# A change to a kernel

A Trainium2 kernel in Tile. Each change is traced through the code before it is run; then its result is given, and at the end why.

## The inputs

From the reference program:

~~~python
D_MODEL = 1024
BATCH = 1
SEQ = 512
DEPTH = 2
N_META = 16
D_CONV = D_MODEL
CONV_WIDTH = 31
D_RWKV = D_MODEL
HEAD_SIZE = 64
N_RWKV_HEADS = D_RWKV // HEAD_SIZE
RANK_W = 64
RANK_A = 64
RANK_G = 128
D_FF = 2816
LN_EPS = 1e-5
GN_EPS = 64e-5
ALPHA = (2 * DEPTH) ** 0.25
BETA = (8 * DEPTH) ** -0.25
RWKV_COLS = 3 * D_RWKV + RANK_W + RANK_A + RANK_G
N_IN = 2 * D_CONV + RWKV_COLS + 2 * D_MODEL
kernel_name = "hybrid_conformer_rwkv7_macaron_deepnorm"
_drawn_inputs = setup_inputs
def setup_inputs(seed: int = 0) -> dict:
    key = jax.random.key(seed)
    ks = iter(jax.random.split(key, 40))
    nrm = lambda shape, s: jax.random.normal(next(ks), shape, jnp.float32) * s
    gain = lambda shape: 1.0 + nrm(shape, 0.02)
    D, F, Ld = D_MODEL, D_FF, DEPTH
    return {
        "x": nrm((BATCH, SEQ, D), 1.0),
        "meta_tokens": nrm((N_META, D), 1.0),
        "ln1_g": gain((Ld, D)), "ln1_b": nrm((Ld, D), 0.02),
        "ffn1_wg": nrm((Ld, D, F), D ** -0.5),
        "ffn1_wu": nrm((Ld, D, F), D ** -0.5),
        "ffn1_wd": nrm((Ld, F, D), F ** -0.5 * BETA),
        "w_in": nrm((Ld, D, N_IN), D ** -0.5),
        "time_mix": jax.random.uniform(next(ks), (Ld, RWKV_COLS), jnp.float32),
        "conv_w": nrm((Ld, CONV_WIDTH, D_CONV), CONV_WIDTH ** -0.5),
        "conv_b": nrm((Ld, D_CONV), 0.02),
        "conv_ln_g": gain((Ld, D_CONV)), "conv_ln_b": nrm((Ld, D_CONV), 0.02),
        "conv_wo": nrm((Ld, D_CONV, D), D_CONV ** -0.5),
        "w0": jax.random.uniform(next(ks), (Ld, D_RWKV), jnp.float32, -6.0, 1.0),
        "w_up": nrm((Ld, RANK_W, D_RWKV), 0.5 * RANK_W ** -0.5),
        "a0": nrm((Ld, D_RWKV), 0.1),
        "a_up": nrm((Ld, RANK_A, D_RWKV), RANK_A ** -0.5),
        "g_up": nrm((Ld, RANK_G, D_RWKV), RANK_G ** -0.5),
        "k_k": 0.85 + nrm((Ld, D_RWKV), 0.02),
        "k_a": gain((Ld, D_RWKV)),
        "r_k": nrm((Ld, N_RWKV_HEADS, HEAD_SIZE), 0.1),
        "lnx_g": gain((Ld, D_RWKV)), "lnx_b": nrm((Ld, D_RWKV), 0.02),
        "rwkv_wo": nrm((Ld, D_RWKV, D), D_RWKV ** -0.5),
        "w_out": nrm((Ld, D, D), D ** -0.5 * BETA),
        "ln2_g": gain((Ld, D)), "ln2_b": nrm((Ld, D), 0.02),
        "ffn2_wg": nrm((Ld, D, F), D ** -0.5),
        "ffn2_wu": nrm((Ld, D, F), D ** -0.5),
        "ffn2_wd": nrm((Ld, F, D), F ** -0.5 * BETA),
        "ln3_g": gain((Ld, D)), "ln3_b": nrm((Ld, D), 0.02),
    }
def setup_inputs(seed=0):
    import zlib
    import numpy as np
    out = dict(_drawn_inputs(seed))
    spreads = {}
    factors = {'conv_b': 8.0,
     'conv_ln_g': 8.0,
     'conv_ln_b': 8.0,
     'w_up': 8.0,
     'a0': 8.0,
     'k_k': 8.0,
     'k_a': 8.0,
     'lnx_g': 8.0,
     'lnx_b': 8.0}
    for name, (base, spread) in spreads.items():
        noise = np.random.default_rng([zlib.crc32(name.encode()), seed]).standard_normal(out[name].shape)
        drawn = base * np.exp(spread * noise) if base else spread * noise
        out[name] = __import__('jax').numpy.asarray(drawn.astype(out[name].dtype))
    for name, factor in factors.items():
        out[name] = (out[name] * factor).astype(out[name].dtype)
    return out
~~~

## The kernel

This version passes the check below. Parts that the changes do not touch are left out, as marked.

~~~python
from contextlib import ExitStack
import concourse.bass as bass
import concourse.tile as tile
from concourse import mybir
from concourse.masks import make_identity
F32 = mybir.dt.float32
F32R = mybir.dt.float32r
I32 = mybir.dt.int32
AF = mybir.ActivationFunctionType
ALU = mybir.AluOpType
AX = mybir.AxisListType
PSUM = bass.MemoryType.PSUM
DRAM = bass.MemoryType.DRAM
P = 128
D = 1024
KT = D // P
SEQ = 512
NM = 16
T = NM + SEQ
DEPTH = 2
F = 2816
FT = F // P
FH = FT // 2
TAPS = 31
HS = 64
C = 64
NCH = SEQ // C
LN_EPS = 1e-5
GN_EPS = 64e-5
ALPHA = (2 * DEPTH) ** 0.25
DECAY = 0.6065306597126334
REUSE = "tile"
WB = (2, 2)
XW = (2, 2)
XF = 4
TAIL = 3
JTAIL = 4
HEAD = 2
LOTS = (2, 2, 2, 1)
LOW = [(j, o) for o in range(8) for j in (0, 2)] + [(1, o) for o in range(8)]
NORMB = "ch"
GNACT = ()
POST_LATE = 0
SC_LATE = 50
CUTA = 1
CUTD = 1
CUTS = 2
CVL = 1
YQ = (3,)
JHEAD = 2
BONB = 1
SQ = 1
AEARLY = 0
AHEAD = (1, 2)
B4 = 4
TMP = 2
FILL = ((0, 0, 0, 0, 0, 0), 2, (0, 0, 0, 0, 0, 2), (5, 5, 7, 7), ((0, 0, 0, 0, 0, 1), (0, 0, 0, 0, 0, 0)))
CONV_LATE = 4000
CONV_CUT = 1
POST = 1
NEWTON = 1
LB = 4
START = (2, 0)
META = (1, 7)
VECS = ["ln1_g", "ln1_b", "conv_b", "conv_ln_g", "conv_ln_b", "w0", "a0", "k_k", "k_a",
        "r_k", "lnx_g", "lnx_b", "ln2_g", "ln2_b", "ln3_g", "ln3_b"]
class Trunk:
    def __init__(self, ctx, tc, ins, out):
        self.ctx, self.tc, self.nc, self.d, self.out = ctx, tc, tc.nc, ins, out
    def nosync(self, later, earlier):
        self.tc.add_manual_dep(
            later.ins, earlier.ins.name,
            mybir.DependencyInfo(mybir.DependencyClass.NoSync, mybir.DependencyReason.DATA),
            reason="psum accumulation group order")
    def split(self, x, hi, lo):
        self.nc.scalar.copy(hi, x)
        self.nc.vector.tensor_tensor(lo, x, hi.bitcast(F32), op=ALU.subtract)
    def wunit(self, *srcs, dst=None):
        srcs = [s if isinstance(s, tuple) else (slice(0, P), s) for s in srcs]
        kt = srcs[0][1].shape[1]
        raw = self.wp.tile([P, KT, P], F32, name="w_raw", bufs=WB[0])
        if dst is None:
            pool, bufs = self.wring[self.wi % len(self.wring)]
            self.wi += 1
            dst = [pool.tile([P, KT, P], F32R, name=x, bufs=bufs) for x in ("w_hi", "w_lo")]
# ... lines 86 to 89 left out
        for i in range(0, kt, n):
            k = slice(i, i + n)
            if self.cuts == 1 or not CUTA:
                continue
            self.nc.scalar.copy(hi[:, k], raw[:, k])
        if self.cuts == 1 or not CUTA:
            self.nc.scalar.copy(hi[:, :kt], raw[:, :kt])
        if not CUTD:
# ... lines 98 to 102 left out
    def ring(self, *pools):
        self.wring = [x for x in pools for _ in range(x[1])]
        self.wi = 0
    def stream(self, jobs, tail=0, before=None, ahead=None, between=None):
        def run(js):
            ws = [load() for load, mac, evac in js]
            if js is end and ahead is not None and AEARLY:
                ahead()
            for h in range(2):
                if h == 1 and js is end and between is not None:
                    if ahead is not None and not AEARLY:
                        ahead()
                    between()
# ... lines 116 to 121 left out
        for job in jobs[:len(jobs) - tail]:
            run([job])
        if before is not None:
            before()
        run(end)
    @staticmethod
    def together(products):
        for _ in zip(*products):
            pass
    def enter(self, name, **kw):
        pool = self.tc.tile_pool(name=name, bufs=1, reuse_waits=REUSE, **kw)
        return pool, pool.__enter__()
    @staticmethod
    def leave(pool):
        pool.__exit__(None, None, None)
    def mac1(self, pm, w, x, s, nk, xk=0, first=True, last=True):
        hi, lo = w
        xh, xl = x
        for k in range(nk):
            for j, (a, b) in enumerate(((hi, xh), (hi, xl), (lo, xh))):
                self.nc.tensor.matmul(pm, a[:, k, :], b[:, xk + k, s],
                                      start=first and k == 0 and j == 0,
                                      stop=last and k == nk - 1 and j == 2)
            yield
    def halves(self, x, t0, n):
        return x[:, t0:t0 + 2 * n].rearrange("p (h n) -> p h n", h=2)
    def mac(self, pm, w, x, t0, n, nk, wk=0, xk=0, first=True, last=True):
        hi, lo = w
        xh, xl = x
        nc = self.nc
        for k in range(nk):
            for j, (a, b) in enumerate(((hi, xh), (hi, xl), (lo, xh))):
                for h in range(2):
                    s = t0 + h * n
                    nc.tensor.matmul(
                        pm[:, h, :n], a[:, wk + k, :], b[:, xk + k, s:s + n],
                        start=first and k == 0 and j == 0,
                        stop=last and k == nk - 1 and j == 2)
    def setup(self):
        nc, tc, ctx = self.nc, self.tc, self.ctx
        cp = self.cp = ctx.enter_context(tc.tile_pool(name="const", bufs=1))
        self.lp = ctx.enter_context(tc.tile_pool(name="layer", bufs=2))
        self.wp = ctx.enter_context(tc.tile_pool(name="weights", bufs=3))
        self.w0 = (self.wp, WB[1])
        self.dp = ctx.enter_context(tc.tile_pool(name="scratch", bufs=1, space=DRAM))
        self.ident = cp.tile([P, P], F32, name="ident")
        make_identity(nc, self.ident)
        self.ones = cp.tile([P, P], F32, name="ones")
        nc.vector.memset(self.ones, 1.0 / D)
        self.bones = cp.tile([P, P], F32, name="bones")
# ... lines 172 to 174 left out
        self.msk = cp.tile([P, 2, C], F32, name="msk")
        nc.vector.memset(self.msk, 1.0)
        self.msk0 = cp.tile([NM, 2, NM], F32, name="msk0")
# ... lines 178 to 186 left out
        self.mskb = cp.tile([C, 3 * NM], F32, name="mskb")
# ... lines 188 to 192 left out
        self.smask = cp.tile([P, T], F32, name="smask")
# ... lines 194 to 196 left out
        self.eps = cp.tile([P, 1], F32, name="eps")
        nc.vector.memset(self.eps, LN_EPS)
        self.e1 = [cp.tile([P, T + 1], F32, name=f"e1_{i}") for i in range(2)]
# ... lines 200 to 202 left out
        self.xh = cp.tile([P, KT, T], F32R, name="xh")
        self.xl = cp.tile([P, KT, T], F32R, name="xl")
# ... lines 205 to 207 left out
        self.cuts = 1
    def fetch_x(self, h, room):
        y, ssum, sq = room
        y = y.rearrange("p k t -> p (k t)")
        rows = [(self.d["meta_tokens"], NM, sq())] if h == 0 else []
        rows += [(self.d["x"][0, i * P:(i + 1) * P, :], P, y[:, i * D:(i + 1) * D])
                 for i in (2 * h, 2 * h + 1)]
        tiles = []
        for src, n, t in rows:
            t = t[0:n, 0:D]
            self.nc.sync.dma_start(out=t, in_=src)
            tiles.append((t, n))
        return tiles
    def turn_x(self, h, tiles, mm):
        nc = self.nc
        a = h * (NM + 2 * P)
        for o in range(KT):
            ps, m = mm(), 0
            for t, n in tiles:
                nc.tensor.transpose(ps[:, m:m + n], t[:, o * P:(o + 1) * P], self.ident[:n, :n])
                m += n
            hi = self.xh[:, o, a:a + m]
            nc.scalar.copy(hi, ps[:, :m])
            nc.vector.tensor_tensor(self.xl[:, o, a:a + m], ps[:, :m], hi.bitcast(F32),
                                    op=ALU.subtract)
    def layer_vectors(self, l, room, mm):
# ... lines 234 to 244 left out
        vec = lp.tile([P, P], F32, name="vec")
# ... lines 246 to 249 left out
        tm = lp.tile([P, 26], F32, name="tm")
        nc.scalar.copy(tm, ps[:, P:P + 26])
        omtm = lp.tile([P, 26], F32, name="omtm")
# ... lines 253 to 257 left out
        cw = lp.tile([P, KT, TAPS], F32, name="cw")
        nc.scalar.mul(cw.rearrange("p o t -> p (o t)"), ps[:, :KT * TAPS], 0.5)
        v8 = lambda x: vec[:, VECS.index(x) * KT:(VECS.index(x) + 1) * KT]
        nkk = lp.tile([P, KT], F32, name="nkk")
        nc.vector.tensor_scalar_mul(nkk, v8("k_k"), -1.0)
        omka = lp.tile([P, KT], F32, name="omka")
        nc.vector.tensor_scalar(omka, v8("k_a"), -0.5, 1.0,
                                op0=ALU.mult, op1=ALU.add)
        half = lp.tile([P, 2, KT], F32, name="half")
# ... lines 267 to 269 left out
    def use_layer(self, l):
        self.vec, self.tm, self.omtm, self.cw, self.nkk, self.omka, self.half = self.layers[l]
    def v1(self, name, o, vec=None):
        i = VECS.index(name) * KT + o
        return (self.vec if vec is None else vec)[:, i:i + 1]
    def rsqrt(self, x, np_, n):
        nc = self.nc
        y, t = (self.mp.tile([P, 16], F32, name=f"rs{i}", bufs=2)[0:np_, 0:n] for i in range(2))
# ... lines 278 to 291 left out
    def layer_norm(self, h, y, ssum, t0, n, gname, bname, pool, st, dst, vec, silu=False):
# ... lines 293 to 298 left out
        for g in range(2):
# ... lines 300 to 302 left out
            sq = pool.tile([P, 4, 264], F32, name="ln_sq", bufs=2)
            nc.scalar.activation(sq[:, :, :n], yh[:, ks], AF.Square)
            sqs.append(sq)
        rstd = pool.tile([P, 264], F32, name="ln_rstd", bufs=2)
# ... lines 307 to 334 left out
    def add_sum(self, ssum, y, o, s):
        if o == 1:
            self.nc.vector.tensor_tensor(ssum[:, s], y[:, 0, s], y[:, 1, s], op=ALU.add)
        elif o > 1:
            self.nc.vector.tensor_tensor(ssum[:, s], ssum[:, s], y[:, o, s], op=ALU.add)
    def residual(self, y, o, s):
        for part in self.x:
            self.nc.vector.scalar_tensor_tensor(
                y[:, o, s], part[:, o, s].bitcast(F32), ALPHA, y[:, o, s],
                op0=ALU.mult, op1=ALU.add)
    def ffn(self, l, which, t0, n, gname, bname, pre, final=False, head=None, extra=()):
# ... lines 346 to 351 left out
        def mm(name="mm", bufs=6):
            return pp.tile([P, 512], F32, name=name, bufs=bufs)
        def st():
            return mm("st", 2)
        def up(fc, f):
            cs = slice(fc * P, (fc + 1) * P)
            def load():
                return self.wunit(wg[:, :, cs]), self.wunit(wu[:, :, cs])
            def mac(w, h):
                ps = mm(), mm()
                return ps, [self.mac1(ps[i][:, :n], w[i], self.x, tok[h], KT) for i in range(2)]
            def evac(h, ps):
                g = fp.tile([P, 264], F32, name="g", bufs=3)[:, :n]
                nc.scalar.activation(g, ps[0][:, :n], AF.Silu)
                nc.vector.tensor_tensor(g, g, ps[1][:, :n], op=ALU.mult)
                self.split(g, hh[:, f, tok[h]], hl[:, f, tok[h]])
# ... lines 368 to 371 left out
            def load():
                return [self.wunit(wd[:, fh * FH + a:fh * FH + b, cs]) for a, b in cuts]
            def mac(w, h):
                pd = mm()
                return pd, [self.mac1(pd[:, :n], wi, (hh, hl), tok[h], b - a, a, a == 0, b == FH)
                            for wi, (a, b) in zip(w, cuts)]
            def evac(h, pd):
                yv = y[:, o, tok[h]]
                if fh == 0:
                    nc.scalar.mul(yv, pd[:, :n], 0.5)
                    self.residual(y, o, tok[h])
                else:
                    nc.vector.scalar_tensor_tensor(yv, pd[:, :n], 0.5, yv,
                                                   op0=ALU.mult, op1=ALU.add)
                    self.add_sum(ssum, y, o, tok[h])
# ... lines 387 to 394 left out
        def room():
            nonlocal fpool, fp, y, ssum, hh, hl
            fpool, fp = self.enter(f"ffn{l}{which}")
            y = fp.tile([P, KT, T], F32, name="y")
            ssum = fp.tile([P, T], F32, name="ssum")
            hh, hl = (fp.tile([P, FH, T], F32R, name=x) for x in ("hh", "hl"))
            return y, ssum, lambda: fp.tile([P, 4, 264], F32, name="ln_sq", bufs=2).rearrange(
                "p k t -> p (k t)")
# ... lines 403 to 410 left out
        def heads(h):
            ps, products = zip(*(jobs[j][1](ws[j], h) for j in range(m)))
            self.together([x for xs in products for x in xs])
            return ps
# ... lines 415 to 427 left out
        def norm(h, st=st):
            yield from self.layer_norm(h, y, ssum, t0, n, gname, bname, fp, st,
                                       None if final else self.x, self.layers[l][0])
        def before():
            if which == 1:
                self.ring(self.w0, *self.wy)
        first = norm(0)
        self.stream(jobs[m:], TAIL, before,
                    lambda: self.fetch_ahead(l, which), lambda: next(first))
        next(first)
        def rest(st):
            norm1 = norm(1, st)
            next(norm1)
            yield
            next(norm1)
            self.leave(fpool)
            yield
        if not final:
            self.leave(ppool)
# ... lines 447 to 452 left out
    def more_weights(self, l, which):
        self.wypool, p = self.enter(f"wy{l}{which}")
        self.wy = [(p, XF)]
    def fetch_ahead(self, l, which):
        if which == 1:
            self.ring(*self.wx, self.w0)
            self.ahead = [self.load_in(c, l) for c in (40, 41, KT, 0)]
        elif l + 1 < DEPTH or which == 0:
            l, which = (l, 2) if which == 0 else (l + 1, 1)
            for j in range(AHEAD[which - 1]):
                self.ahead.append(tuple(
                    self.wunit(self.d[f"ffn{which}_{x}"][l].rearrange("(k p) c -> p k c", p=P)
                               [:, :, j * P:(j + 1) * P]) for x in ("wg", "wu")))
    def store(self, y, t0, n, pool, mm):
        nc = self.nc
        for i in range(SEQ // P):
            a = t0 + i * P
            ot = pool.tile([P, D], F32, name="ot", bufs=2)
            for g in range(2):
                ps = mm()
                for o in range(4):
                    nc.tensor.transpose(ps[:, o * P:(o + 1) * P], y[:, 4 * g + o, a:a + P],
                                        self.ident)
                (nc.vector.tensor_copy, nc.scalar.copy)[g](ot[:, g * 512:(g + 1) * 512], ps)
            nc.sync.dma_start(out=self.out[0, i * P:(i + 1) * P, :], in_=ot)
    def mixer(self, l, last, pre, more):
# ... lines 479 to 481 left out
        dram = lambda name, shape: self.dp.tile(shape, F32, name=f"{name}{l}")
# ... lines 483 to 487 left out
        self.ds, self.as_, self.ggs = dram("dscr", [D, T]), dram("ascr", [D, T]), dram("ggscr", [D, T])
        self.ms = dram("mscr", [4, NCH * 4, C, C])
        self.ms0 = dram("mscr0", [4, 4, NM, NM])
        self.xs0 = dram("xscr0", [4, 4, NM, NM])
        self.xd = dram("xdscr", [4, 2, P, NM, NM])
        ppool, self.pp = self.enter(f"mix_ps{l}", space=PSUM)
        pms = [self.mm() for _ in range(2)]
        self.glu0 = [self.sc() for _ in range(2)]
        first = [[pm[:, h, :T // 2] for h in range(2)] for pm in pms]
        first.append([pm[:, :T // 2] for pm in self.glu0])
        self.loaded = {0: self.ahead.pop()}
        pre = pre(lambda: self.sm("tr"))
        next(pre)
        for h in range(2):
            self.together([self.mac1(pm[h], w, self.x, slice(h * (T // 2), (h + 1) * (T // 2)), KT)
                           for w, pm in zip(self.ahead, first)])
            next(pre)
        self.ahead = []
        self.ring(self.w0)
        cpool, self.cvp = self.enter(f"conv{l}")
        self.cu = []
        for i in range(2):
            u = self.cvp.tile([P, TAPS - 1 + T], F32, name=f"cu{i}")
            nc.vector.memset(u[:, 0:TAPS - 1], 0.0)
            self.cu.append(u)
        mpool, self.mp = self.enter(f"mix{l}")
        fill = []
        for ct in range(KT):
            fill += [lambda ct=ct: self.glu_b(ct), lambda ct=ct: self.glu_a(ct)]
        fill += [lambda o=o: self.gate(o) for o in range(2 * KT)]
        def filler(n):
            for _ in range(min(n, len(fill))):
                fill.pop(0)()
        self.mixer_begin(pms, filler)
        def prep(q, fills):
            Q = {}
            for n, _ in zip(fills, self.prep(q, Q)):
                filler(n)
            return Q
        Q = prep(0, FILL[0])
        for c, _ in enumerate(self.scores(0, Q)):
            if c == META[0]:
                self.meta_inverse(0, Q)
        self.meta(0, Q)
        self.inverse(0, Q)
        filler(FILL[1])
        N = prep(1, FILL[2])
        post = iter(())
        self.cuts = CUTS
        for q in range(4):
            scores = self.scores(q + 1, N) if q < 3 else iter(())
            for c, _ in enumerate(self.scan(q, Q)):
                with self.tc.high_priority(offset=-SC_LATE):
                    next(scores, None)
                if c >= POST:
                    with self.tc.high_priority(offset=-POST_LATE):
                        next(post, None)
                if c == META[0] and q < 3:
                    self.meta_inverse(q + 1, N)
                if c == META[1] and q < 3:
                    self.meta(q + 1, N)
            for _ in scores:
                pass
            for _ in post:
                pass
            if q < 3:
                self.inverse(q + 1, N)
            post = self.post(q, Q)
            filler(FILL[3][q])
            Q, N = N, prep(q + 2, FILL[4][q]) if q < 2 else None
        filler(2 * KT + 2 * KT)
        for _ in post:
            pass
        self.cuts = 1
        self.leave(mpool)
        self.leave(ppool)
        self.leave(cpool)
        return self.mixer_end(more(l + 1))
    def mm(self):
        return self.pp.tile([P, 2, 512], F32, name="mm", bufs=2)
    def sc(self):
        return self.pp.tile([P, 512], F32, name="sc", bufs=2)
    def load_in(self, col, l=None):
        w = self.d["w_in"][self.l if l is None else l].rearrange("(k p) c -> p k c", p=P)
        return self.wunit(w[:, :, col * P:(col + 1) * P])
    def proj(self, col):
        w = self.loaded.pop(col) if col in self.loaded else self.load_in(col)
        pm = self.mm()
        self.mac(pm, w, self.x, 0, T // 2, KT)
        return pm
    def tv(self, x):
        return self.halves(x, 0, T // 2)
    def pv(self, pm):
        return pm[:, :, :T // 2]
    def token_mix(self, pm, i, out):
        nc = self.nc
        e = self.e1[self.e1i]
        self.e1i ^= 1
        nc.scalar.activation(self.halves(e, 1, T // 2), self.pv(pm), AF.Copy,
                             scale=self.tm[:, i:i + 1])
        nc.vector.scalar_tensor_tensor(self.tv(out), self.pv(pm), self.omtm[:, i:i + 1],
                                       self.tv(e[:, 0:T]), op0=ALU.mult, op1=ALU.add)
    def tmp(self, name="tmp", bufs=TMP, dt=F32):
        return self.mp.tile([P, T], dt, name=name, bufs=bufs)
    def mixer_begin(self, zs, filler):
        nc, mp, d = self.nc, self.mp, self.d
# ... lines 594 to 603 left out
        nc.vector.scalar_tensor_tensor(xg[1], z, 1.0, xg[0].bitcast(F32), op0=ALU.add,
                                       op1=ALU.subtract)
        filler(START[0])
        acts = (lambda o: (AF.Sigmoid, self.v1("w0", o), 1.0),
                lambda o: (AF.Tanh, self.half[:, 0, o:o + 1], 0.5))
        up = [(d["w_up"], slice(0, 64)), (d["a_up"], slice(64, P))]
        w = self.wunit(*((r, u[self.l].rearrange("r (o c) -> r o c", c=P)) for u, r in up))
        bank = [self.sc, lambda: self.sm("tr"), self.sc, lambda: self.sm("ch")]
        if LB == 1:
            bank = [self.sc]
        self.bi = 0
        stage = {}
        def lowrank(w, x, o, r, dst, act=None):
            if act is None:
                t = self.tmp("v", 4) if o % 2 else mp.tile([P, NCH * 4, 32], F32, name="b4",
# ... lines 619 to 624 left out
            for h in range(2):
# ... lines 626 to 628 left out
                for j, (a, b) in enumerate(((0, 0), (0, 1), (1, 0))):
                    nc.tensor.matmul(pm, w[a][r, o, :], x[b][r, s], start=j == 0, stop=j == 2)
                if act is None:
                    nc.vector.tensor_scalar_mul(t[:, s], pm, 0.5)
                else:
# ... lines 634 to 636 left out
        wg = self.wunit(d["g_up"][self.l].rearrange("r (o c) -> r o c", c=P))
        todo = [[lambda o=o, r=r, act=act, dst=dst: lowrank(w, x, o, r, dst, act)
                 for o in range(KT)]
                for (_, r), act, dst in zip(up, acts, (self.ds, self.as_))]
        todo.append([lambda o=o: lowrank(wg, xg, o, slice(0, P), self.ggs) for o in range(KT)])
        for j, o in LOW:
            todo[j][o]()
        filler(START[1])
        self.sb = mp.tile([P, NCH, 4, 2 * C], F32, name="sb")
        self.ut = mp.tile([P, NCH * 4, C], F32, name="ut")
# ... lines 647 to 651 left out
        self.dd = mp.tile([P, NCH * 4, C], F32, name="dd")
        nc.gpsimd.memset(self.dd, 0.0)
    def glu_b(self, ct):
        self.glu_s = self.tmp("glus", 1)
        gv = self.tv(self.glu_s)
        if ct == 0:
            for h, pb in enumerate(self.glu0):
                self.nc.scalar.activation(gv[:, h], pb[:, :T // 2], AF.Tanh, scale=0.5)
        else:
            self.nc.scalar.activation(gv, self.pv(self.proj(8 + ct)), AF.Tanh, scale=0.5)
    def glu_a(self, ct):
        nc = self.nc
        pa = self.proj(ct)
        nc.vector.scalar_tensor_tensor(self.tv(self.glu_s), self.tv(self.glu_s), 1.0, self.pv(pa),
                                       op0=ALU.add, op1=ALU.mult)
        nc.sync.dma_start(out=self.us[ct * P:(ct + 1) * P, :], in_=self.glu_s)
        with self.tc.high_priority(offset=-CONV_LATE):
            self.conv(ct)
    def conv(self, ct):
# ... lines 671 to 674 left out
        acc = cvp.tile([P, T], F32, name="cacc", bufs=1)
# ... lines 676 to 685 left out
    def gate(self, o):
        pg = self.proj(50 + o if o < KT else 42 + o - KT)
        s = self.tmp("glus", 1)
        self.nc.scalar.activation(self.tv(s), self.pv(pg), AF.Tanh, scale=0.5)
        a = self.t0
        self.nc.sync.dma_start(out=self.gs[o * P:(o + 1) * P, a:], in_=s[:, a:])
    def rows(self):
        return self.mp.tile([P, 2, 2, 2, T], F32, name="G", bufs=2)
    def prep(self, q, Q):
        Q.update({"G": self.rows(), "FB": [], "v": [],
                  "pc": self.mp.tile([P, 4, NCH + 1], F32, name="pc", bufs=2)})
        for p in range(2):
            yield from self.prep_pair(q, p, Q)
    def prep_pair(self, q, p, Q):
        nc, mp = self.nc, self.mp
# ... lines 701 to 704 left out
        G = Q["G"][:, p]
        FB = mp.tile([P, 2 * T], F32, name="FB", bufs=2)
# ... lines 707 to 731 left out
        rs = mp.tile([P, 10], F32, name="rs", bufs=1)
        rx = self.tmp()[:, :4 * P].rearrange("p (j h v) -> p j h v", j=4, h=2)
        rx0 = mp.tile([P, P], F32, name="rx", bufs=1)[0:NM].rearrange("a (h v) -> a h v", h=2)
# ... lines 735 to 745 left out
        pi = mp.tile([P, 1 + NM + NCH * (C + 1)], F32, name="pi", bufs=1)
# ... lines 747 to 755 left out
        def decayed(out, x, shift):
            nc.vector.tensor_tensor(out[:, 0:NM], x[:, 0:NM], pi[:, shift:shift + NM],
                                    op=ALU.mult)
            nc.vector.tensor_tensor(chunks(out), chunks(x), pim[:, :, shift:shift + C],
                                    op=ALU.mult)
# ... lines 761 to 781 left out
        rk = mp.tile([P, P], F32, name="rk", bufs=1)
        nc.scalar.activation(rk, self.bones, AF.Copy, scale=self.v1("r_k", i))
        bon = self.tmp()
# ... lines 785 to 797 left out
    def sm(self, name):
        return self.pp.tile([P, 512], F32, name=name, bufs=1)
    def scores(self, q, Q):
        nc, mp = self.nc, self.mp
        G, FB, SB = Q["G"], Q["FB"], self.sb
        tr = self.sm("tr")
        for p in range(2):
            for f in range(2):
                nc.tensor.transpose(tr[0:NM, f * 256 + p * P:f * 256 + (p + 1) * P],
                                    FB[p][:, f * NM:(f + 1) * NM], self.ident)
        kb0 = self.small["kb"]
        nc.scalar.copy(kb0, tr[0:NM, :])
        Q["kb0"] = kb0.rearrange("p (f h v) -> p f h v", f=2, h=4)
        ps = [self.sc(), self.sc()]
        s0 = Q["s0"] = self.small["s"].rearrange(
            "a (e p f g t) -> a e p f g t", e=2, p=2, f=2, g=2)
        for e in range(2):
            p0 = ps[e][0:NM, 0:4 * 2 * NM].rearrange("a (p f x) -> a p f x", p=2, f=2)
            r = slice(HS * e, HS * e + HS)
            for p in range(2):
                for f in range(2):
                    nc.tensor.matmul(p0[:, p, f, :], FB[p][r, f * NM:(f + 1) * NM],
                                     G[r, p, 1, :, 0:NM], start=True, stop=True)
            nc.vector.tensor_tensor(s0[:, e].rearrange("a p f g t -> a (p f) g t"),
                                    ps[e][0:NM, 0:4 * 2 * NM]
                                    .rearrange("a (x g t) -> a x g t", g=2, t=NM),
                                    self.msk0[:, None].to_broadcast([NM, 4, 2, NM]), op=ALU.mult)
            nc.sync.dma_start(out=self.ms0[q, e::2].rearrange("h j t -> j h t"),
                              in_=s0[:, e, :, 1, 0, :])
        yield
        for c in range(NCH):
            cs = slice(NM + c * C, NM + (c + 1) * C)
            fs = slice(2 * cs.start, 2 * cs.stop)
            ps = [self.sc(), self.sc()]
            for p in range(2):
                nc.tensor.transpose(ps[0][:, 256 + p * P:256 + (p + 1) * P], FB[p][:, fs],
                                    self.ident)
            nc.scalar.copy(SB[:, c, :, C:2 * C],
                           ps[0][:, 256:512].rearrange("p (h v) -> p h v", h=4))
            U = self.ut[C:P, 4 * c:4 * c + 4, :]
            for e in range(2):
                r = slice(HS * e, HS * e + HS)
                for p in range(2):
                    nc.tensor.matmul(ps[e][:, p * P:(p + 1) * P], FB[p][r, fs],
                                     G[r, p, 1, :, cs], start=True, stop=True)
                pv = ps[e][:, 0:2 * P].rearrange("a (p f t) -> a p f t", p=2, f=2)
                nc.scalar.copy(U.rearrange("a (p e) t -> a p e t", e=2)[:, :, e], pv[C:P, :, 0, :])
                mask = self.msk[:, :, None].to_broadcast([P, 2, 2, C])
                nc.vector.tensor_tensor(SB[:, c, e::2, 0:C], pv[:, :, 1, :], mask[:, 1],
                                        op=ALU.mult)
                nc.vector.tensor_tensor(G[0:C, :, e, 0, cs], pv[0:C, :, 0, :], mask[0:C, 0],
                                        op=ALU.mult)
            nc.sync.dma_start(out=self.ms[q, 4 * c:4 * c + 4].rearrange("h j t -> j h t"), in_=U)
            yield
    def substitution(self, np_, load, cuts=1):
        nc, mp = self.nc, self.mp
        M, X, XT = (mp.tile([P, NM, NM], F32, name=x, bufs=1)[0:np_] for x in ("im", "ix", "it"))
# ... lines 855 to 859 left out
        for j in range(NM - 1):
            w, k = NM - 1 - j, j + 1
            todo = []
            y = mp.tile([P, 64], F32, name="is", bufs=2)
# ... lines 864 to 876 left out
    def inverse(self, q, Q):
        nc, mp = self.nc, self.mp
        N = NCH * 4
        G, dd = Q["G"].rearrange("a p e f t -> a (p e) f t"), self.dd
        blocks = [slice(NM * b, NM * b + NM) for b in range(4)]
        def load(M):
            for b, r in enumerate(blocks):
                nc.sync.dma_start(out=M[b * N:(b + 1) * N], in_=self.ms[q, :, r, r])
        for f, x in enumerate(self.substitution(P, load, LOTS[q])):
            nc.sync.dma_start(out=self.xd[q, f], in_=x)
        for f in range(2):
            for b, r in enumerate(blocks):
                o = slice(C * (1 - f) + NM * b, C * (1 - f) + NM * b + NM)
                nc.sync.dma_start(out=dd[o, :, r], in_=self.xd[q, f, b * N:(b + 1) * N]
                                  .rearrange("s t i -> t s i"))
        W, S = 3 * NM, N // 4
        groups = []
        for g in range(2):
            t = mp.tile([P, NCH * 4, 32], F32, name="b4", bufs=B4)
            t = t[0:C].rearrange("p a b -> p (a b)")
            for u in range(2):
                i = 2 * g + u
                k = slice(i * S, (i + 1) * S)
                y = G[0:C, :, 1, NM + 2 * i * C:NM + 2 * (i + 1) * C].rearrange(
                    "a h (c t) -> a c h t", t=C)
                groups.append((self.ut[C:P, k], dd[C:P, k], dd[0:C, k], y,
                               t[:, u * S * W:(u + 1) * S * W].rearrange("p (s i) -> p s i", i=W)))
        bank = [self.sc, self.sc, lambda: self.sm("tr"), lambda: self.sm("ch")]
        for (U, d, dt, y, vt), ps in zip(groups, bank):
            ps = ps()
            for i in range(S):
                nc.tensor.matmul(ps[0:C, i * W:(i + 1) * W], U[:, i, :], d[:, i, 0:W],
                                 start=True, stop=True)
            nc.vector.tensor_tensor(vt, ps[0:C, 0:S * W].rearrange("p (s i) -> p s i", i=W),
                                    self.mskb[:, None, :].to_broadcast([C, S, W]), op=ALU.mult)
            nc.scalar.copy(y, dt.rearrange("a (c h) t -> a c h t", h=4))
        for b0 in range(1, 4):
            w = C - NM * b0
            for (U, d, dt, y, vt), ps in zip(groups, bank):
                ps = ps()
                for i in range(S):
                    x = dt[:, i] if b0 == 1 else y[:, i // 4, i % 4]
                    nc.tensor.matmul(ps[0:W, i * w:(i + 1) * w], vt[:, i, :], x[:, NM * b0:C],
                                     start=True, stop=True)
                pv = ps[:, 0:S * w].rearrange("p (c h t) -> p c h t", h=4, t=w)
                for b in range(b0, 4):
                    nc.scalar.copy(y[0:NM * b, :, :, NM * b:NM * b + NM],
                                   pv[0:NM * b, :, :, NM * (b - b0):NM * (b - b0) + NM])
    def new_state(self):
        return self.mp.tile([P, 4, HS], F32, name="sv", bufs=2)
    def meta_inverse(self, q, Q):
        nc = self.nc
        X, XT = self.substitution(4, lambda M: nc.sync.dma_start(out=M, in_=self.ms0[q]))
        nc.sync.dma_start(out=self.xs0[q], in_=XT)
        xt0 = self.mp.tile([P, 64], F32, name="xt", bufs=1)[0:NM].rearrange("a (s t) -> a s t", s=4)
        nc.sync.dma_start(out=xt0, in_=self.xs0[q].rearrange("s i t -> i s t"))
        Q["xt0"] = xt0
    def meta(self, q, Q):
        nc, pc, xt0 = self.nc, Q["pc"], Q["xt0"]
        hc = lambda x: x.rearrange("p (h v) -> p h v", h=4)
        tr = self.sm("tr")
# ... lines 938 to 942 left out
        ch = self.sm("ch")
        for h in range(4):
            nc.tensor.matmul(ch[0:NM, h * HS:(h + 1) * HS], s0[:, h % 2, h // 2, 0, 0, :],
                             v0[:, h, :], start=True, stop=True)
        sa0 = hc(self.small["u"])
        nc.scalar.copy(sa0, hc(ch[0:NM, 0:256]))
        ch = self.sm("ch")
        for h in range(4):
            nc.tensor.matmul(ch[0:NM, h * HS:(h + 1) * HS], xt0[:, h, :], sa0[:, h, :],
                             start=True, stop=True)
        nc.scalar.copy(sa0, hc(ch[0:NM, 0:256]))
        ch = self.sm("ch")
        self.pairs([(ch[HS:P, h * HS:(h + 1) * HS], kb0[:, 0, h, :], v0[:, h, :],
                     kb0[:, 1, h, :], sa0[:, h, :]) for h in range(4)])
        Q["sv"] = sv = self.mp.tile([P, 4, HS], F32, name="sv0", bufs=1)
        nc.vector.tensor_tensor(sv[HS:P], hc(ch[HS:P, 0:256]),
                                pc[HS:P, :, 0:1].to_broadcast([HS, 4, HS]), op=ALU.mult)
        Q["y0"] = None
        if not self.last:
            ch = self.sm("ch")
            self.pairs([(ch[0:NM, h * HS:(h + 1) * HS], s0[:, h % 2, h // 2, 0, 1, :], v0[:, h, :],
                         s0[:, h % 2, h // 2, 1, 1, :], sa0[:, h, :]) for h in range(4)])
            y0 = self.small[f"y{q % 3}"].rearrange("a (m h v) -> a m h v", m=1, h=4)
            nc.scalar.copy(y0[:, 0], hc(ch[0:NM, 0:256]))
            Q["y0"] = y0
    def scan(self, q, Q):
        nc, mp = self.nc, self.mp
        G, SB, pc, sv = Q["G"], self.sb, Q["pc"], Q["sv"]
        hc = lambda x: x.rearrange("p (h v) -> p h v", h=4)
        ysb = mp.tile([P, NCH * 4, 32], F32, name="b4", bufs=B4)
        ysb = ysb.rearrange("p a b -> p (a b)").rearrange("p (m h v) -> p m h v", m=4, h=4)
        Q["y"] = ysb
        for c in range(NCH):
            cs = slice(NM + c * C, NM + (c + 1) * C)
            left = lambda h: slice(h * HS, (h + 1) * HS)
            right = lambda h: slice(256 + h * HS, 256 + (h + 1) * HS)
            tr = self.sm("tr")
            for p in range(2):
                nc.tensor.transpose(tr[0:C, p * P:(p + 1) * P], Q["v"][p][:, cs], self.ident)
            nc.scalar.copy(sv[0:C], hc(tr[0:C, 0:256]))
            va, w = (mp.tile([P, 4, HS], F32, name=x, bufs=2) for x in ("va", "w0"))
            nc.scalar.copy(va[0:C], hc(tr[0:C, 0:256]))
            for h in range(4):
                nc.tensor.matmul(tr[0:C, right(h)], G[:, h // 2, h % 2, 0, cs], sv[:, h, :],
                                 start=True, stop=True)
            nc.scalar.copy(w[0:C], hc(tr[0:C, 256:512]))
            for h in range(4):
                nc.tensor.matmul(tr[C:P, right(h)], G[0:C, h // 2, h % 2, 1, cs], w[0:C, h, :],
                                 start=True, stop=True)
            nc.scalar.copy(va[C:P], hc(tr[C:P, 256:512]))
            nsv = None
            ch = self.sm("ch")
            if c + 1 < NCH:
                for h in range(4):
                    nc.tensor.matmul(ch[HS:P, left(h)], SB[:, c, h, C:2 * C], va[:, h, :],
                                     start=True, stop=True)
                nsv = self.new_state()
                nc.vector.tensor_tensor(nsv[HS:P], hc(ch[HS:P, 0:256]), sv[HS:P], op=ALU.add)
                nc.vector.tensor_tensor(nsv[HS:P], nsv[HS:P],
                                        pc[HS:P, :, c + 1:c + 2].to_broadcast([HS, 4, HS]),
                                        op=ALU.mult)
            ro = C * (c % 2)
            self.pairs([(ch[ro:ro + C, right(h)], G[HS:P, h // 2, h % 2, 1, cs], sv[HS:P, h, :],
                         SB[:, c, h, 0:C], va[:, h, :]) for h in range(4)])
            nc.scalar.copy(ysb[ro:ro + C, c // 2], hc(ch[ro:ro + C, 256:512]))
            sv = nsv
            yield
    def pairs(self, items):
        prev = None
        for out, a1, b1, a2, b2 in items:
            m = self.nc.tensor.matmul(out, a1, b1, start=True, stop=False)
            if prev is not None:
                self.nosync(m, prev)
            prev = self.nc.tensor.matmul(out, a2, b2, start=False, stop=True)
            self.nosync(prev, m)
    def group_norm(self, y, np_, m):
        nc, mp = self.nc, self.mp
        g = 4 * m
        yv = y.rearrange("p m h v -> p (m h) v")
        st = mp.tile([P, 16], F32, name="gn_st", bufs=2)
        sq = mp.tile([P, NCH * 4, 32], F32, name="b4", bufs=B4)
        sq = sq.rearrange("p a b -> p (a b)").rearrange("p (g v) -> p g v", v=HS)
        sb = st[:np_, :g, None].to_broadcast([np_, g, HS])
        nc.vector.reduce_sum(st[:np_, :g], yv, axis=AX.X)
        if m in GNACT:
            mu = mp.tile([P, 16], F32, name="gn_mu", bufs=2)
            nc.vector.tensor_scalar_mul(mu, st, -1.0 / HS)
            for i in range(g):
                nc.scalar.activation(sq[:, i], yv[:, i], AF.Square, bias=mu[:, i:i + 1],
                                     accum_out=st[:, i:i + 1])
            nc.vector.tensor_scalar(st, st, 1.0 / HS, GN_EPS, op0=ALU.mult, op1=ALU.add)
            rstd = self.rsqrt(st, np_, g)
            nc.vector.tensor_tensor(mu, mu, rstd, op=ALU.mult)
            for i in range(g):
                nc.scalar.activation(yv[:, i], yv[:, i], AF.Identity, bias=mu[:, i:i + 1],
                                     scale=rstd[:, i:i + 1])
            return
        nc.vector.tensor_scalar_mul(st[:np_, :g], st[:np_, :g], 1.0 / HS)
        nc.vector.tensor_tensor(yv, yv, sb, op=ALU.subtract)
        nc.scalar.activation(sq[:np_, :g], yv, AF.Square)
        nc.vector.reduce_sum(st[:np_, :g], sq[:np_, :g], axis=AX.X)
        nc.vector.tensor_scalar(st[:np_, :g], st[:np_, :g], 1.0 / HS, GN_EPS,
                                op0=ALU.mult, op1=ALU.add)
        rstd = self.rsqrt(st[:np_, :g], np_, g)
        nc.vector.tensor_tensor(yv, yv, rstd[:, :, None].to_broadcast([np_, g, HS]), op=ALU.mult)
    def post(self, q, Q):
        nc, mp = self.nc, self.mp
        ysb, y0 = Q["y"], Q["y0"]
        a, parts = self.t0, []
        if q == 3:
            room = self.rows().rearrange("a p e f t -> a (p e f t)")
        for k in range(4):
            p, g = divmod(k, 2)
            if k == 0 or q < 3 and g == 0:
                bufs = [mp.tile([P, NM + 2 * P], F32, name=x, bufs=1) for x in ("bon", "gg", "yf")]
            elif q < 3:
                bufs = [self.tmp(x, 1) for x in ("cum", "pinv", "kp")]
            else:
                bufs = [room[:, j * (NM + 2 * P):] for j in range(3 * k - 3, 3 * k)]
            b, e = ((a, NM + 2 * P), (NM + 2 * P, T))[g]
            parts.append((p, 2 * q + p, g, b, e, *(x[:, 0:e - b] for x in bufs)))
        if q == 3:
            for p, i, g, b, e, bon, gg, yf in parts:
                self.post_load(i, b, e, bon, gg)
        self.group_norm(ysb, P, NCH // 2)
        yield
        if y0 is not None:
            self.group_norm(y0, NM, 1)
        yield
        for p, i, g, b, e, bon, gg, yf in parts:
            if q < 3:
                self.post_load(i, b, e, bon, gg)
            pt = self.sm("tr") if q < 3 or p + g == 0 else (
                self.sm("ch") if p + g == 1 and g else self.sc())
            if g == 0 and y0 is not None:
                nc.tensor.transpose(pt[:, 0:NM], y0[:, 0, 2 * p:2 * p + 2, :], self.ident[:NM, :NM])
            for j in range(2):
                o = NM + (2 * g + j) * P - b
                nc.tensor.transpose(pt[:, o:o + P], ysb[:, 2 * g + j, 2 * p:2 * p + 2, :],
                                    self.ident)
            nc.scalar.activation(yf, pt[:, 0:e - b], AF.Identity,
                                 bias=self.v1("lnx_b", i), scale=self.v1("lnx_g", i))
            nc.vector.tensor_tensor(yf, yf, bon, op=ALU.add)
            nc.vector.tensor_tensor(yf, yf, gg, op=ALU.mult)
            (nc.scalar if q in YQ else nc.sync).dma_start(
                out=self.ys[i * P:(i + 1) * P, b:e], in_=yf)
            yield
    def post_load(self, i, b, e, bon, gg):
        cs = slice(i * P, (i + 1) * P)
        self.nc.sync.dma_start(out=gg, in_=self.ggs[cs, b:e])
        self.nc.sync.dma_start(out=bon, in_=self.bs[cs, b:e])
    def mixer_end(self, wx):
        nc, tc, l = self.nc, self.tc, self.l
        t0, n = self.t0, self.n
        s = slice(t0, t0 + 2 * n)
        jpool, jp = self.enter(f"join{l}")
        ppool, pp = self.enter(f"join_ps{l}", space=PSUM)
        big = lambda: jp.tile([P, KT, T], F32, name="big", bufs=2)
        parts = lambda: (jp.tile([P, KT, T], F32R, name="bh", bufs=2),
                         jp.tile([P, KT, T], F32R, name="bl", bufs=2))
        tok = [slice(t0 + h * n, t0 + (h + 1) * n) for h in range(2)]
        self.ring(self.w0, *self.wx)
        def mm(name="mm", bufs=6):
            return pp.tile([P, 512], F32, name=name, bufs=bufs)
        def st():
            return mm("st", 2)
        def gated(g0, wname, x, h, first):
            wo = self.d[wname][l].rearrange("(k p) c -> p k c", p=P)
            for os in ([range(JHEAD)] if first and JHEAD else []) + [
                    (o,) for o in range(JHEAD if first else 0, KT)]:
                items = []
                for o in os:
                    g = jp.tile([P, T], F32, name="g", bufs=2)
# ... lines 1116 to 1120 left out
                for w, i, po, gv, hv in items:
                    if len(os) == 1:
                        self.together([self.mac1(po, w, x, i, KT)])
                    nc.vector.scalar_tensor_tensor(hv if first else gv, gv, 1.0, po,
                                                   op0=ALU.add, op1=ALU.mult)
                    if not first:
                        nc.vector.tensor_tensor(hv, hv, gv, op=ALU.add)
        cv, h = big(), big()
        ssum = jp.tile([P, T], F32, name="ssum", bufs=1)
        csv = self.cs.rearrange("(o p) t -> p o t", p=P)
        yr = parts()
        yrv = self.ys.rearrange("(o p) t -> p o t", p=P)
        def fetch(*os):
            for o in os:
                nc.sync.dma_start(out=h[:, o, s], in_=yrv[:, o, s])
                self.split(h[:, o, s], yr[0][:, o, s], yr[1][:, o, s])
# ... lines 1137 to 1141 left out
        for o in range(KT):
            if not CVL:
                nc.sync.dma_start(out=cv[:, o, s], in_=csv[:, o, s])
            self.add_sum(ssum, cv, o, s)
        yc = parts()
        for i in range(2):
            for _ in self.layer_norm(i, cv, ssum, t0, n, "conv_ln_g", "conv_ln_b", jp, st, yc,
# ... lines 1149 to 1157 left out
        gated(KT, "conv_wo", yc, h, False)
        hp = parts()
        for o in range(KT):
            hv, hi = h[:, o, s], hp[0][:, o, s]
            nc.scalar.mul(hi, hv, 0.5)
            nc.vector.scalar_tensor_tensor(hp[1][:, o, s], hv, 0.5, hi.bitcast(F32),
                                           op0=ALU.mult, op1=ALU.subtract)
        wl = [x.rearrange("p k t -> p (k t)") for x in parts()]
        wo = self.d["w_out"][l].rearrange("(k p) c -> p k c", p=P)
        ssum = jp.tile([P, T], F32, name="ssum", bufs=1)
        def out(o):
            def load():
                dst = None
                if o >= KT - JTAIL:
                    a = (o - KT + JTAIL) * KT * P
                    dst = [x[:, a:a + KT * P].rearrange("p (k c) -> p k c", c=P) for x in wl]
                return self.wunit(wo[:, :, o * P:(o + 1) * P], dst=dst)
            def mac(w, i):
                po = mm()[:, :n]
                return po, [self.mac1(po, w, hp, tok[i], KT)]
            def evac(i, po):
                nc.vector.tensor_tensor(y[:, o, tok[i]], y[:, o, tok[i]], po, op=ALU.add)
                self.add_sum(ssum, y, o, tok[i])
            return load, mac, evac
        def norm(i, st=st):
            return self.layer_norm(i, y, ssum, t0, n, "ln2_g", "ln2_b", jp, st, self.x, self.vec)
        first = norm(0)
        self.stream([out(o) for o in range(KT)], JTAIL, None,
                    lambda: self.fetch_ahead(l, 0), lambda: next(first))
        next(first)
        self.leave(ppool)
        def rest(st):
            norm1 = norm(1, st)
            next(norm1)
            yield
            next(norm1)
            self.leave(jpool)
            yield
        return wx, rest
    def run(self, stages=None):
        self.setup()
        def more(l):
            pool, p = self.enter(f"wx{l}")
            self.wx = [(p, XW[min(l, 1)])]
            return pool
# ... lines 1203 to 1205 left out
        tiles = []
        def head(mm, room):
            self.room = room
            tiles.append(self.fetch_x(0, room))
            self.turn_x(0, tiles[0], mm)
            tiles.append(self.fetch_x(1, room))
        def rest(st):
            yield
            self.turn_x(1, tiles[1], st)
            yield
# ... lines 1216 to 1221 left out
            def before_mixer(st, rest=rest, wx=wx):
                rest = rest(st)
                next(rest)
                yield
                next(rest)
                yield
                for p in [self.wypool] + wx:
                    self.leave(p)
                self.wy = []
                yield
# ... lines 1232 to 1237 left out
_INS = ["x", "meta_tokens", "ln1_g", "ln1_b", "ffn1_wg", "ffn1_wu", "ffn1_wd", "w_in",
# ... lines 1239 to 1241 left out
def kernel(**inputs):
# ... lines 1243 to 1247 left out
    for name in _INS:
        a = _np.ascontiguousarray(inputs[name])
        arrays[f"in_{name}_dram"] = a
        aps[name] = nc.dram_tensor(f"in_{name}_dram", a.shape, mybir.dt.from_np(a.dtype),
                                   kind="ExternalInput").ap()
    out = nc.dram_tensor("out_0_dram", (1, SEQ, D), F32, kind="ExternalOutput").ap()
# ... lines 1254 to 1258 left out
~~~

## The check

Each version is built for the chip and then run in the instruction-level simulator with its race detector on. The run must end, and the outputs must be finite and agree with the reference within bounds. A version can fail by a data race, a semaphore race, a deadlock, NaN or inf, wrong values, a read of memory that it has not written, or a refusal by the build. The simulator fills memory that was never written with NaN and refuses most reads of bytes that still belong to an earlier tile. Tile gives a tile its slot at its first write; tiles of one tag take their slots in the order in which the code first writes them, while other ready work may be reordered; a deadlock over slots is found when the kernel is built.

## Change 1, to the kernel above

~~~diff
--- before.py
+++ after.py
@@ -40,6 +40,8 @@
 LOW = [(j, o) for o in range(8) for j in (0, 2)] + [(1, o) for o in range(8)]
 NORMB = "ch"
 GNACT = ()
+G3 = 3
+G3L = 0
 POST_LATE = 0
 SC_LATE = 50
 CUTA = 1
@@ -536,12 +538,17 @@
         self.cuts = CUTS
         for q in range(4):
             scores = self.scores(q + 1, N) if q < 3 else iter(())
+            early = None
             for c, _ in enumerate(self.scan(q, Q)):
                 with self.tc.high_priority(offset=-SC_LATE):
                     next(scores, None)
                 if c >= POST:
-                    with self.tc.high_priority(offset=-POST_LATE):
-                        next(post, None)
+                    next(post, None)
+                if q == 3 and c >= G3:
+                    if early is None:
+                        early = self.post(q, Q)
+                    with self.tc.high_priority(offset=-G3L):
+                        next(early) if c < G3 + 5 else None
                 if c == META[0] and q < 3:
                     self.meta_inverse(q + 1, N)
                 if c == META[1] and q < 3:
@@ -552,12 +559,12 @@
                 pass
             if q < 3:
                 self.inverse(q + 1, N)
-            post = self.post(q, Q)
+            post = early or self.post(q, Q)
             filler(FILL[3][q])
             Q, N = N, prep(q + 2, FILL[4][q]) if q < 2 else None
-        filler(2 * KT + 2 * KT)
         for _ in post:
             pass
+        filler(2 * KT + 2 * KT)
         self.cuts = 1
         self.leave(mpool)
         self.leave(ppool)
@@ -1062,9 +1069,13 @@
             b, e = ((a, NM + 2 * P), (NM + 2 * P, T))[g]
             parts.append((p, 2 * q + p, g, b, e, *(x[:, 0:e - b] for x in bufs)))
         if q == 3:
+            parts.sort(key=lambda x: x[2])
             for p, i, g, b, e, bon, gg, yf in parts:
                 self.post_load(i, b, e, bon, gg)
-        self.group_norm(ysb, P, NCH // 2)
+            yield
+            self.group_norm(ysb[:, 0:2], P, 2)
+        else:
+            self.group_norm(ysb, P, NCH // 2)
         yield
         if y0 is not None:
             self.group_norm(y0, NM, 1)
@@ -1072,8 +1083,9 @@
         for p, i, g, b, e, bon, gg, yf in parts:
             if q < 3:
                 self.post_load(i, b, e, bon, gg)
-            pt = self.sm("tr") if q < 3 or p + g == 0 else (
-                self.sm("ch") if p + g == 1 and g else self.sc())
+            elif p == 0 and g:
+                self.group_norm(ysb[:, 2:4], P, 2)
+            pt = self.sm("tr") if q < 3 or p == 0 and g else self.sm("ch") if g else self.sc()
             if g == 0 and y0 is not None:
                 nc.tensor.transpose(pt[:, 0:NM], y0[:, 0, 2 * p:2 * p + 2, :], self.ident[:NM, :NM])
             for j in range(2):
~~~

### Trace

1. The diff, hunk by hunk.
 - Constants: `G3 = 3`, `G3L = 0`.
 - Mixer loop: `early = None`. `post` is advanced without its priority wrapper (`POST_LATE` is 0). For q == 3 and c >= 3, a generator `early = self.post(3, Q)` is advanced inside the scan.
 - After the scan: `post = early or self.post(q, Q)`. The final `filler` moves behind the draining of `post`.
 - `post`, q == 3: parts are sorted by g, all loads come first, then a new `yield`, then `group_norm(ysb[:, 0:2], P, 2)`.
 - `post`, parts loop: `group_norm(ysb[:, 2:4], P, 2)` before part (p=0, g=1), and another choice of PSUM tag for `pt` ("tr", "ch" or "sc").
 - Tags touched: bon, gg, yf (bufs=1 each), G (2), b4 (4), gn_st (2), rs0/rs1 (2), tr, ch, sc.

2. Is `ysb` ready for the early norm? `scan` writes `ysb[ro:ro + C, c // 2]`, so indices 0 and 1 are complete after chunks 0 to 3. The loop body at c runs after chunk c has been yielded. The `early` steps are: c=3, loads; c=4, norm of `ysb[:, 0:2]`; c=5, the optional y0 norm; c=6, part (0,0); c=7, part (1,0). The guard `c < G3 + 5` is 8, so five steps run. Parts (0,1) and (1,1) run after the scan, and the norm of `ysb[:, 2:4]` precedes both. Part (p, 0) transposes indices 0 and 1 only (`2 * g + j`). The data order holds. `Q["y"]` is set by the first step of `scan`, before c=3, and `Q["y0"]` comes from `meta(3)`, called in the q=2 iteration at c=7.

3. Shapes of the halved norm. `g = 4 * m` = 8, `st[:P, :8]` fits [P,16], and `sq` views b4 as 1024 floats, 16 groups of 64, of which 8 are used. The statistics are per (m, h), so halving along m changes no value. `GNACT = ()` leaves the other branch unused. This place closes.

4. `room = self.rows()`, tag G with two slots. G is made for q=0, 1, 2, 3 and then for `room`, whose slot follows G of q=2. Its readers after `prep(2)` are `scores(2)`, `inverse(2)` and `scan(2)`, all written before the q=3 loop. The live G of q=3 is in the other slot. Parts use offsets j*272 for j up to 8: 8*272 + 272 = 2448 at most, below 2*2*2*528 = 4224. This closes on the bounds.

5. Source of the loads: `post_load` reads `self.ggs[cs, b:e]` and `self.bs[cs, b:e]`. The first comes from `lowrank` in `mixer_begin`. The writer of `bs` is in left-out lines of `prep_pair`; `prep(3)` runs at the end of the q=1 iteration, far ahead. No new hazard is visible.

6. PSUM: during q == 3, `scores` is `iter(())`, so the two "sc" slots are free of score traffic. The early parts g=0 use `self.sc()`, the scan uses "tr" and "ch", and part (0,1) uses "tr" and (1,1) "ch" after the scan. Each `pt` is read by one activation and then released, so these tags form an ordinary chain.

7. The one-slot tags bon, gg and yf now have two generators interleaved. While scan(3) runs, `post` is post(2), started at c=1 because `POST = 1`. Its steps by hand:
 - c=1: allocations and norm of ysb(2); c=2: y0 norm.
 - c=3: part k=0, with `post_load` writing bon/gg.
 - c=4: part k=1, tags cum, pinv, kp.
 - c=5: part k=2; c=6: part k=3.
 The line `if k == 0 or q < 3 and g == 0` gives k=0 and k=2 of post(2) each a new tile of tags bon, gg and yf with bufs=1. For post(3) it gives k=0 a further tile of each, and the others come from `room`.

8. Order of first writes. Slots go at the first write, so the tile() calls at c=1 decide nothing. For q < 3 the load stands inside the parts loop: `if q < 3: self.post_load(i, b, e, bon, gg)`. For q == 3 all loads stand in front of the first yield. In each trip `next(post, None)` precedes `next(early)`. Thus:
 - bon and gg: post(2) k=0 at c=3; post(3) k=0 at c=3, by the early loads; post(2) k=2 at c=5.
 - yf, first written by `nc.scalar.activation(yf, pt...)`: post(2) k=0 at c=3; post(2) k=2 at c=5; post(3) k=0 at c=6.
 The two orders disagree about post(2) k=2 and post(3) k=0.

9. Question: does that disagreement close a cycle?
 - bon of post(2) k=2 needs the single bon slot, held by post(3) k=0 until its reader `nc.vector.tensor_tensor(yf, yf, bon, op=ALU.add)` has run at c=6.
 - That reader needs yf of post(3) k=0, whose first write needs the single yf slot.
 - That slot is held by post(2) k=2 until its add, its multiply and the `dma_start(... in_=yf)` have run.
 - The add of post(2) k=2 reads bon of post(2) k=2, which is where the chain began.
 Each link is a slot release or a data dependency. The gg tag gives the same cycle through the multiply.

10. Can reordering escape? Other ready work may move, but tiles of one tag are first written in code order, so post(2) k=2 cannot take bon ahead of post(3) k=0, nor can post(3) k=0 take yf ahead of post(2) k=2. `high_priority(offset=-G3L)` has offset 0 and cannot change the order within a tag. Could post(2) have finished before c=3? Its k=2 part is its fifth step, counted from c=1, hence c=5. The yield counts do not depend on y0, since that `yield` is unconditional.

11. The old order for comparison: post(3) was created only after `for _ in post: pass` had drained post(2), so bon, gg and yf all had the order k=0, k=2, then post(3) k=0. The early call removes exactly that separation.

12. Remaining places. Moving `filler` behind `post` changes the order of any remaining fill work only, and `glus` is not used by `post`. The b4 tag has four slots: `ysb` of q=2 and q=3 plus one `sq` at a time fit. No new buffer enlarges the SBUF or PSUM total.

13. Weighing. The values, bounds and PSUM uses traced above hold. The slot cycle bon → yf → bon exists on every schedule that keeps the within-tag order, and it appears in both layers, whatever `y0` is. It is met before any simulated value matters, as a deadlock over slots found when the kernel is built. The forecast is a deadlock.

Verdict before the run: it deadlocks (chance of passing: 4 in 100).

### Result

The version deadlocked.

~~~text
DeadlockException: Deadlock detected!
Tile bon_11655 (needed by I-11895, InstDMACopy from kernel.py::1105) is waiting for a slot of tag 'bon' (without tag= or offset=, a tile's tag is its name) of pool 'mix0' (bufs=1); all of that tag's slots are held by bon_11784.
Tile gg_11656 (needed by I-11894, InstDMACopy from kernel.py::1104) is waiting for a slot of tag 'gg' (without tag= or offset=, a tile's tag is its name) of pool 'mix0' (bufs=1); all of that tag's slots are held by gg_11785.
Tile yf_11786 (needed by I-11973, InstActivation from kernel.py::1095) is waiting for a slot of tag 'yf' (without tag= or offset=, a tile's tag is its name) of pool 'mix0' (bufs=1); all of that tag's slots are held by yf_11657.
Tile w_raw_12928 (needed by I-12931, InstDMACopy from kernel.py::90) is waiting for a slot of tag 'w_raw' (without tag= or offset=, a tile's tag is its name) of pool 'weights' (bufs=2); all of that tag's slots are held by w_raw_12808, w_raw_12868.
If the tiles on a line above must be live at the same time, raise bufs= for their tag or give some of them another tag.
  line 1266, in kernel: with tile.TileContext(nc) as tc, ExitStack() as ctx:
~~~

## Trying a fix

Steps 8 and 9 found it: gg_11785 and bon_11784 belong to post(3) k=0 and block post(2) k=2's gg_11656 and bon_11655, whose yf_11657 blocks yf_11786. The repair can keep post(3) off these one-slot tags; `room` has space. The w_raw line is likely downstream.

~~~diff
--- before.py
+++ after.py
@@ -1061,10 +1061,10 @@
         for k in range(4):
             p, g = divmod(k, 2)
-            if k == 0 or q < 3 and g == 0:
+            if q < 3 and g == 0:
                 bufs = [mp.tile([P, NM + 2 * P], F32, name=x, bufs=1) for x in ("bon", "gg", "yf")]
             elif q < 3:
                 bufs = [self.tmp(x, 1) for x in ("cum", "pinv", "kp")]
             else:
-                bufs = [room[:, j * (NM + 2 * P):] for j in range(3 * k - 3, 3 * k)]
+                bufs = [room[:, j * (NM + 2 * P):] for j in range(3 * k, 3 * k + 3)]
             b, e = ((a, NM + 2 * P), (NM + 2 * P, T))[g]
             parts.append((p, 2 * q + p, g, b, e, *(x[:, 0:e - b] for x in bufs)))
~~~

With all twelve buffers of post(3) in `room`, only post(2) uses bon, gg and yf during scan(3), in one order, so the cycle is gone. The last buffer ends at 12 * 272 = 3264 of 4224 columns, and no slot is added. `room` waits only for readers of the q=2 G, all written earlier. The remaining risk is a second fault hidden behind the deadlock, in the interleaved PSUM or b4 tags; their chains look acyclic. Chance of passing: 90 in 100.

The patched version passed the check.

The run confirms that without bon, gg and yf in post(3) the build orders the program and its values pass; it tested both changed lines together and was not on a chip. The patch cures the fault and keeps the early start of `post(3)` inside the scan. The `w_raw` wait is gone without a change to its pool, so it did follow from the cycle. "The last buffer ends at 12 * 272 = 3264" is false: its width is 256, so it ends at 3248. `room` waits for writers of the q = 2 G too. Two slots per tag would also break the cycle, if SBUF has room.

## Why change 1 failed

The deciding rule is the check's: Tile gives a slot at the first write, and tiles of one tag are first written in code order, so with one slot a later tile waits for the last use of the one before. With one slot each, two tags must not serve two computations in opposite orders when each computation holds its tile of one tag while it waits for its tile of the other. Before the change, `for _ in post: pass` drained the generator of q = 2 before the one of q = 3 was made, which kept all three orders alike.

On a chip. The build stops while the instructions are being ordered, so no program exists and nothing reaches a chip.

The trace in hindsight. Step 9 decided it, on the first-write order in step 8. Step 5 rested on left-out lines of `prep_pair` for `bs`. The G slot of `room`, the halved norm and the PSUM tags, which the deadlock left unrun, are in the patched version, and it passed.

To carry over. When a generator is started while an earlier instance of it is still running, list for each one-slot tag the order of first writes by both instances; if two such tags come in opposite orders, and each instance must hold its tile of one while it waits for its tile of the other, the build deadlocks.
